# A change to a kernel

A Trainium2 kernel in raw Bass. Each change is traced through the code before it is run; then its result is given, and at the end why.

## The inputs

From the reference program:

~~~python
D_MODEL = 1024
BATCH = 1
SEQ = 256
DEPTH = 2
HEAD_DIM = 128
A_HEADS = D_MODEL // HEAD_DIM
B_HEADS = D_MODEL // HEAD_DIM
HGRN_CHUNK = 64
MOBA_BLOCK = 256
MOBA_TOPK = 3
MOBA_QCHUNK = 16
D_FF = ((8 * D_MODEL // 3 + 255) // 256) * 256
N_EXPERTS = 8
MOE_TOPK = 2
D_FF_EXPERT = 7 * D_MODEL // 2
N_A = DEPTH // 2
N_B = DEPTH - N_A
N_DENSE = (DEPTH + 1) // 2
N_MOE = DEPTH // 2
EPS = 1e-6
kernel_name = "yoco_hgrn2_moba_moe_trunk"
_drawn_inputs = setup_inputs
def setup_inputs(seed: int = 0) -> dict:
    key = jax.random.key(seed)
    ks = jax.random.split(key, 20)
    f32 = jnp.float32
    def dense(k, shape, fan_in):
        return jax.random.normal(k, shape, f32) * (fan_in ** -0.5)
    def gain(k, shape):
        return 1.0 + 0.02 * jax.random.normal(k, shape, f32)
    D = D_MODEL
    return {
        "x": jax.random.normal(ks[0], (BATCH, SEQ, D), f32),
        "attn_norm": gain(ks[1], (DEPTH, D)),
        "ffn_norm": gain(ks[2], (DEPTH, D)),
        "hgrn_w_in": dense(ks[3], (N_A, D, 4 * D), D),
        "hgrn_lb_logits": jax.random.normal(ks[4], (N_A, D), f32),
        "hgrn_out_norm": gain(ks[5], (N_A, D)),
        "hgrn_w_o": dense(ks[6], (N_A, D, D), D),
        "kv_norm": gain(ks[7], (D,)),
        "w_kv": dense(ks[8], (D, 2 * D), D),
        "moba_w_q": dense(ks[9], (N_B, D, D), D),
        "moba_w_o": dense(ks[10], (N_B, D, D), D),
        "ffn_w_gu": dense(ks[11], (N_DENSE, D, 2 * D_FF), D),
        "ffn_w_down": dense(ks[12], (N_DENSE, D_FF, D), D_FF),
        "moe_router": dense(ks[13], (N_MOE, D, N_EXPERTS), D),
        "moe_w_gu": dense(ks[14], (N_MOE, N_EXPERTS, D, 2 * D_FF_EXPERT), D),
        "moe_w_down": dense(ks[15], (N_MOE, N_EXPERTS, D_FF_EXPERT, D), D_FF_EXPERT),
        "final_norm": gain(ks[16], (D,)),
    }
def setup_inputs(seed=0):
    import zlib
    import numpy as np
    out = dict(_drawn_inputs(seed))
    spreads = {}
    factors = {}
    for name, (base, spread) in spreads.items():
        noise = np.random.default_rng([zlib.crc32(name.encode()), seed]).standard_normal(out[name].shape)
        drawn = base * np.exp(spread * noise) if base else spread * noise
        out[name] = __import__('jax').numpy.asarray(drawn.astype(out[name].dtype))
    for name, factor in factors.items():
        out[name] = (out[name] * factor).astype(out[name].dtype)
    return out
~~~

## The kernel

This version passes the check below. Parts that the changes do not touch are left out, as marked.

~~~python
from contextlib import ExitStack
import numpy as np
import concourse.bass as bass
from concourse import mybir
F32 = mybir.dt.float32
F32R = mybir.dt.float32r
I32 = mybir.dt.int32
U32 = mybir.dt.uint32
ACT = mybir.ActivationFunctionType
ALU = mybir.AluOpType
AX_X = mybir.AxisListType.X
P = 128
EPS = 1e-6
RAW_SLOTS = 6
SPLIT_SLOTS = 3
WARM = (10, 10, 4, 8, 8)
PANEL = 2048
def build_trunk(nc, x, attn_norm, ffn_norm, hgrn_w_in, hgrn_lb_logits, hgrn_out_norm, hgrn_w_o,
                kv_norm, w_kv, moba_w_q, moba_w_o, ffn_w_gu, ffn_w_down,
                moe_router, moe_w_gu, moe_w_down, final_norm, out):
    _, S, D = x.shape
    TT = S // P
    KT = D // P
    H = KT
    CH = 64
    NCH = S // CH
    F = ffn_w_down.shape[1]
    E = moe_w_gu.shape[1]
    FE = moe_w_down.shape[2]
    FG = F // 256
    EG = FE // 512
    SCALE = float(P) ** -0.5
    SLOPES = [2.0 ** (-8.0 * (h + 1) / H) for h in range(H)]
    assert hgrn_w_in.shape[0] == 1 and moba_w_q.shape[0] == 1 and S == 256 and H == 8 and TT == 2
    EXTRA = (2 * S - E) // P
    EXTRA = min(EXTRA, 2 * S // (P + 1))
    NPASS = E + EXTRA
    def halves(v):
        k = v.shape[1] // 2
        return [("k", v[:, 0:k, :]), ("k", v[:, k:2 * k, :])]
    def square(w, c0, kh):
        return halves(w[kh * 512:(kh + 1) * 512, c0:c0 + 512].rearrange("(k p) c -> p k c", p=P))
    dense = []
    for c0 in (D, D + 512, 2 * D, 2 * D + 512, 0, 512, 3 * D, 3 * D + 512):
        dense += [square(hgrn_w_in[0], c0, kh) for kh in range(2)]
    AT_WO = len(dense)
    for c0 in (0, 512):
        dense += [square(hgrn_w_o[0], c0, kh) for kh in range(2)]
    AT_FFN = len(dense)
    gu_view = ffn_w_gu[0].rearrange("(k p) (u f) -> p k u f", p=P, u=2)
    down_view = ffn_w_down[0].rearrange("(k p) c -> p k c", p=P)
    ffn_order = [("G", 0)]
    for j in range(1, FG):
        ffn_order += [("G", j), ("D", j - 1)]
    ffn_order += [("D", FG - 1)]
    ffn_panels = []
    for kind, j in ffn_order:
        if kind == "G":
            for kh in range(2):
                dense.append([("u", gu_view[:, 4 * kh:4 * kh + 4, u, j * 256:(j + 1) * 256]) for u in range(2)])
                ffn_panels.append((kind, j, kh))
        else:
            dense.append(halves(down_view[:, 2 * j:2 * j + 2, :]))
            ffn_panels.append((kind, j, 0))
    AT_Q = len(dense)
    for w, c0 in ((moba_w_q[0], 0), (w_kv, 0), (w_kv, D)):
        for c in (c0, c0 + 512):
            dense += [square(w, c, kh) for kh in range(2)]
    AT_KV = AT_Q + 4
    AT_V = AT_KV + 4
    AT_WO2 = len(dense)
    for c0 in (0, 512):
        dense += [square(moba_w_o[0], c0, kh) for kh in range(2)]
    MOE0 = len(dense)
    order = [("G", 0)]
    for j in range(1, EG):
        order += [("G", j), ("D", j - 1)]
    order += [("D", EG - 1)]
    moe_panels = [(k, j, m) for k, j in order for m in range(4 if k == "G" else 2)]
    NP = len(moe_panels)
    ffn_end = {(k, j): n + 1 for n, (k, j, _) in enumerate(ffn_panels)}
    moe_end = {(k, j): n + 1 for n, (k, j, _) in enumerate(moe_panels)}
    assert NP % RAW_SLOTS == 0 and NP % SPLIT_SLOTS == 0
    GR_IN, GR_WO = 0, 8
    GR_FFN = GR_WO + 2
    GR_Q = GR_FFN
    GR_WO2 = GR_Q + 6
    GROUPS = GR_WO2 + 2
    ctx = ExitStack()
    with ctx:
        def sb(name, shape, dt=F32):
            return ctx.enter_context(nc.sbuf_tensor(name, shape, dt))
        def sem(name):
            return ctx.enter_context(nc.semaphore(name))
        w_raw = sb("w_raw", [P, RAW_SLOTS, PANEL])
        w_hi = sb("w_hi", [P, SPLIT_SLOTS, PANEL], F32R)
        w_lo = sb("w_lo", [P, SPLIT_SLOTS, PANEL], F32R)
        h_hi = sb("h_hi", [P, KT, S], F32R)
        h_lo = sb("h_lo", [P, KT, S], F32R)
        a_hi = sb("a_hi", [P, 2, 512], F32R)
        a_lo = sb("a_lo", [P, 2, 512], F32R)
        x_res = sb("x_res", [P, TT, D])
        junk = sb("junk", [P, D])
        gu = junk[:].rearrange("p (n u f s) -> p n u f s", n=2, u=1, s=S)
        work = [sb(f"work{n}", [P, 2048]) for n in (0, 2, 3, 4, 5)]
        with nc.sbuf_tensor("work1", [P, 2048], F32) as work1, nc.sbuf_tensor("work6", [P, 2048], F32) as work6, \
                nc.sbuf_tensor("work7", [P, 2048], F32) as work7:
            work = [work[0], work1] + work[1:] + [work6, work7]
        rounded1, rounded6, rounded7 = (sb(f"rounded{n}", [P, 2048], F32R) for n in (1, 6, 7))
        qT, kT, zT, tT = work[0], work[1], work[2], work[3]
        v_tm, g_tm = work[4], work[5]
        xn = work[6]
        xn_hi, xn_lo = rounded7[:], rounded6[:]
        router_x = work[6]
        early_raw = [work[n][:] for n in (0, 2, 3, 4)]
        moe_gain = work[5][:, D:2 * D]
        final_gain = work[5][:, 0:D]
        y_hi, y_lo = rounded1[:, 0:D], rounded1[:, D:2 * D]
        bias = [work[2 + h // 5][:, 384 * (h % 5):384 * (h % 5) + 384] for h in range(H)]
        q_hi, q_lo = (w[:].rearrange("p (h s) -> p h s", h=H) for w in (rounded6, rounded7))
        probs = [work[5][:, 0:384], work[5][:, 512:896], junk[:, 0:384], junk[:, 512:896]]
        turned_p = [(work[7], work[6])[h // 5][:, 384 * (h % 5):384 * (h % 5) + 384] for h in range(H)]
        ident = sb("ident", [P, P])
        chunk_mask = sb("chunk_mask", [P, P])
        earlier = sb("earlier", [P, P])
        ones = sb("ones", [P, P])
        slot_id = sb("slot_id", [P, P])
        expert_id = sb("expert_id", [P, E])
        alibi = work[0][:, 0:3 * P]
        scan_keep = sb("scan_keep", [P, NCH, CH])
        gain_rows = sb("gain_rows", [6 * KT, P])
        gains = sb("gains", [P, 6 * KT])
        router = sb("router", [P, KT, E])
        sumsq = sb("sumsq", [P, 5, TT])
        mean_sq = sb("mean_sq", [P, 5, TT])
        std = sb("std", [P, 5, TT])
# ... lines 137 to 158 left out
        ps = ctx.enter_context(nc.psum_tensor("ps", [P, 8, 512], F32))
        CONSTS = 7
        GATES_AT = 12
# ... lines 162 to 164 left out
        hi_ready = sem("hi_ready")
        lo_ready = sem("lo_ready")
        panel_used = sem("panel_used")
        x_loaded = [sem("x_loaded0"), sem("x_loaded1")]
# ... lines 169 to 188 left out
        hi_done = sem("hi_done")
        lo_done = sem("lo_done")
        group_free = [sem("group_free0"), sem("group_free1")]
        sig_ready = sem("sig_ready")
# ... lines 193 to 252 left out
        m_gath = sem("m_gath")
        m_ghi = sem("m_ghi")
# ... lines 255 to 258 left out
        def heads(t):
            return t[:].rearrange("p (h s) -> p h s", h=H)
        def tokens(t):
            return t[:].rearrange("p (t d) -> p t d", t=TT)
        def chunks(t):
            return t[:].rearrange("p (n c) -> p n c", c=CH)
        def pair(g):
            return 4 + 2 * (g % 2)
        BEFORE_EARLY = MOE0 + SPLIT_SLOTS - 1 + RAW_SLOTS - 1
        EARLY = [MOE0 + SPLIT_SLOTS + 8 * n for n in range(len(early_raw))]
        def is_early(c, last):
            return last and c in EARLY
        def raw(c, last):
            return early_raw[EARLY.index(c)] if is_early(c, last) else w_raw[:, c % RAW_SLOTS, :]
        def landed(eng, c, passes=0, last=False):
            if is_early(c, last):
                eng.wait_ge(early_landed[EARLY.index(c)], 32)
            else:
                cycles = c // RAW_SLOTS + 1
                if last:
                    cycles -= sum(e < c and (c - e) % RAW_SLOTS == 0 for e in EARLY)
                eng.wait_ge(raw_landed[c % RAW_SLOTS], passes * (32 * (NP // RAW_SLOTS)) + 32 * cycles)
        def split_hi(act, c, passes=0, last=False):
            if last and c >= MOE0 + NP:
                return
            landed(act, c, passes, last)
            if c >= SPLIT_SLOTS:
                act.wait_ge(panel_used, passes * NP + c - SPLIT_SLOTS + 1)
            nc.scalar.activation(w_hi[:, c % SPLIT_SLOTS, :], raw(c, last), ACT.Copy).then_inc(hi_ready, 1)
        def split_lo(dve, c, passes=0, last=False):
            if last and c >= MOE0 + NP:
                return
            dve.wait_ge(hi_ready, passes * NP + c + 1)
            nc.vector.tensor_tensor(w_lo[:, c % SPLIT_SLOTS, :], raw(c, last),
                                    w_hi[:, c % SPLIT_SLOTS, :].bitcast(F32), ALU.subtract).then_inc(lo_ready, 1)
        def moe_gu(e, j, m):
            v = moe_w_gu[0, e].rearrange("(k p) (u f) -> p k u f", p=P, u=2)
            return [("u", v[:, 2 * m:2 * m + 2, u, j * 512:(j + 1) * 512]) for u in range(2)]
        def moe_down(e, j, m):
            v = moe_w_down[0, e].rearrange("(k p) c -> p k c", p=P)
            return halves(v[:, 4 * j + 2 * m:4 * j + 2 * m + 2, :])
        @block.sync
        def _(sp):
            def load(c, src, passes=0, last=False):
# ... lines 303 to 305 left out
                elif c >= RAW_SLOTS:
                    back = RAW_SLOTS
                    while is_early(c - back, last):
                        back += RAW_SLOTS
                    sp.wait_ge(lo_ready, passes * NP + c - back + 1)
                done = early_landed[EARLY.index(c)] if is_early(c, last) else raw_landed[c % RAW_SLOTS]
                for n, (cut, part) in enumerate(src):
# ... lines 313 to 323 left out
            def panel(c, e, passes, last=False):
                kind, j, m = moe_panels[c - MOE0]
                load(c, moe_gu(e, j, m) if kind == "G" else moe_down(e, j, m), passes, last)
            def expert(e, passes, last=False):
                for c in range(MOE0, MOE0 + NP):
                    if not is_early(c, last):
                        panel(c, e, passes, last)
                    if isinstance(passes, int) and c == BEFORE_EARLY:
                        for early in EARLY:
                            panel(early, E - 1, 0, True)
# ... lines 334 to 393 left out
        def _(act):
# ... lines 395 to 399 left out
            def norm_squares(n):
                for t in range(TT):
                    nc.scalar.activation(junk[:], x_res[:, t, :], ACT.Square,
                                         accum_out=sumsq[:, n, t:t + 1]).then_inc(sq_done, 1)
                    act.wait_ge(sq_done, TT * n + t + 1)
            def norm_root(n):
                act.wait_ge(ms_ready, n + 1)
                nc.scalar.activation(std[:, n, :], mean_sq[:, n, :], ACT.Sqrt).then_inc(std_ready, 1)
            def norm_stats(n):
                norm_squares(n)
                norm_root(n)
            def norm_hi(gain, tr, half, hi=h_hi):
                for b in (2 * half, 2 * half + 1):
                    act.wait_ge(tr_done, tr + b + 1)
                    for i in range(2):
                        ins = nc.scalar.activation(hi[:, 2 * b + i, :], ps[:, b, i * S:(i + 1) * S], ACT.Copy,
                                                   scale=gains[:, gain + 2 * b + i:gain + 2 * b + i + 1])
                    ins.then_inc(hi_done, 1)
            def tokens_out(c, g, i, to, norm):
                act.wait_ge(std_ready, norm + 1)
                act.wait_ge(diag_ready, norm + 1)
                act.wait_ge(panel_used, c + 1)
                for t in range(TT):
                    ins = nc.scalar.activation(tokens(to)[:, t, 512 * i:512 * i + 512], ps[:, pair(g) + t, :], ACT.Copy,
                                               scale=rstd[:, norm, t:t + 1])
                ins.then_inc(group_free[g % 2], 1)
# ... lines 426 to 437 left out
            def outputs_hi(b):
                for t in range(TT):
                    act.wait_ge(ot_done, 2 * b + t + 1)
                    for i in range(4):
                        k = 4 * b + i
                        ins = nc.scalar.activation(h_hi[:, k, t * P:(t + 1) * P], ps[:, 4 + 2 * b + t, i * P:(i + 1) * P], ACT.Copy,
                                                   scale=gains[:, GAIN_OUT + k:GAIN_OUT + k + 1])
                    ins.then_inc(ot_hi, 1)
# ... lines 446 to 521 left out
            def probabilities(h):
                act.wait_ge(max_ready, h + 1)
                p = probs[h % 4]
                for t in range(TT):
                    part = p[:, 0:P] if t == 0 else p[:, P:3 * P]
                    ins = nc.scalar.activation(part, part, ACT.Exp, bias=soft[:, h, 2 + t:3 + t], scale=SCALE,
                                               accum_out=soft[:, h, 4 + t:5 + t])
                ins.then_inc(exp_ready, 1)
            def turned_out(h):
                act.wait_ge(pt_done, h + 1)
                nc.scalar.activation(turned_p[h], ps[:, 2 + h % 2, 0:384], ACT.Copy).then_inc(pt_evac, 1)
            for c in range(AT_Q, AT_WO2):
# ... lines 534 to 541 left out
                if c in (AT_Q, AT_Q + 1):
                    act.wait_ge(lo_done, 12)
                    norm_hi(GAIN_KV, 8, c - AT_Q)
                if c in (AT_V + 1, AT_V + 3):
# ... lines 546 to 549 left out
            for h in range(H):
                act.wait_ge(ov_done, h + 1)
                nc.scalar.activation(h_hi[:, h, :], ps[:, 4 + h % 4, 0:S], ACT.Copy).then_inc(ov_hi, 1)
            split_hi(act, AT_WO2 - 1 + SPLIT_SLOTS)
            def router_tokens(half):
                for b in (2 * half, 2 * half + 1):
                    act.wait_ge(tr_done, 12 + b + 1)
                    for i in range(2):
                        k = 2 * b + i
                        ins = nc.scalar.activation(heads(router_x)[:, k, :], ps[:, b, i * S:(i + 1) * S], ACT.Copy,
                                                   scale=gains[:, GAIN_FFN1 + k:GAIN_FFN1 + k + 1])
                    ins.then_inc(hf_ready, 1)
            for c in range(AT_WO2, MOE0):
                if c == MOE0 - 2:
                    router_tokens(0)
                if c == MOE0 - 1:
                    router_tokens(1)
                    norm_root(3)
                split_hi(act, c + SPLIT_SLOTS)
            def gather_hi(passes):
                for b in range(2):
                    act.wait_ge(m_gath, 2 * passes + b + 1)
                    nc.scalar.activation(h_hi[:, 4 * b:4 * b + 4, 0:P],
                                         ps[:, (7, 2)[b], :].rearrange("p (k s) -> p k s", k=4), ACT.Copy).then_inc(m_ghi, 1)
            for t in range(TT):
# ... lines 575 to 578 left out
            def expert(p, last=False):
                def turned_hi(j):
                    act.wait_ge(m_turn, p * EG + j + 1)
                    act.wait_ge(panel_used, p * NP + MOE0 + (moe_end["D", j - 2] if j >= 2 else 0))
                    nc.scalar.activation(a_hi[:, j % 2, :], ps[:, 6, :], ACT.Copy).then_inc(m_ahi, 1)
                def gate(j, c):
                    act.wait_ge(panel_used, p * NP + MOE0 + c + 1)
                    if j >= 2:
                        act.wait_ge(m_turn, p * EG + j - 1)
                    nc.scalar.activation(junk[:, 512 * (j % 2):512 * (j % 2) + 512], ps[:, 2 * (j % 2), :],
                                         ACT.Silu).then_inc(m_silu, 1)
                for c, (kind, j, m) in enumerate(moe_panels):
                    if kind == "D" and j == EG - 2 and m == 0:
                        turned_hi(EG - 1)
                    if kind == "D" and j == EG - 1 and m == 0 and not last:
                        gather_hi(p + 1)
                    if c == NP - 1:
                        act.wait_ge(panel_used, p * NP + MOE0 + NP)
                        nc.scalar.activation(y_hi, ps[:, 4:6, :].rearrange("p b f -> p (b f)"), ACT.Copy).then_inc(m_yhi, 1)
                    if (kind, j, m) == ("G", EG - 1, 3):
                        gate(j, c)
                    split_hi(act, MOE0 + c + SPLIT_SLOTS, p, last)
                    if isinstance(p, int) and c == GATES_AT - 1:
                        act.wait_ge(gap_ready, 1)
                        nc.scalar.activation(route[:, :, 3, 0:1], route[:, :, 2, 0:1], ACT.Exp).then_inc(gate_exp, 1)
                    if kind == "G" and m == 1 and j >= 1:
                        turned_hi(j - 1)
                    if kind == "G" and m == 3:
                        if j < EG - 1:
                            gate(j, c)
                        if j == 2:
                            act.wait_ge(m_selturn, p + 1)
                            nc.scalar.activation(sel_T[:], ps[:, 7, 0:S], ACT.Copy).then_inc(m_selT, 1)
# ... lines 612 to 627 left out
        def _(dve):
            steps = [0]
            def link(ins):
                steps[0] += 1
                ins.then_inc(dve_step, 1)
                dve.wait_ge(dve_step, steps[0])
            def norm_mean(n):
                dve.wait_ge(sq_done, TT * n + TT)
                nc.vector.tensor_scalar(mean_sq[:, n, :], sumsq[:, n, :], 1.0 / D, EPS, ALU.mult, ALU.add).then_inc(ms_ready, 1)
            def norm_scale(n, ms=True):
                if ms:
                    norm_mean(n)
                dve.wait_ge(std_ready, n + 1)
                link(nc.vector.reciprocal(rstd[:, n, :], std[:, n, :]))
            def norm_row(n, bank=0, ms=True):
                norm_scale(n, ms)
                for t in range(TT):
                    ins = nc.vector.tensor_scalar(diag[:, t, :], ident[:], rstd[:, n, t:t + 1], None, ALU.mult)
                ins.then_inc(diag_ready, 1)
                dve.wait_ge(row_done, n + 1)
                nc.vector.tensor_copy(rms_row[:], ps[:, bank, 0:S]).then_inc(row_ready, 1)
                dve.wait_ge(row_ready, n + 1)
            def norm_lo(gain, done, half, hi=h_hi, lo=h_lo):
                for b in (2 * half, 2 * half + 1):
                    dve.wait_ge(hi_done, done + b + 1)
                    for i in range(2):
                        k = 2 * b + i
                        ins = nc.vector.scalar_tensor_tensor(lo[:, k, :], ps[:, b, i * S:(i + 1) * S],
                                                             gains[:, gain + k:gain + k + 1], hi[:, k, :].bitcast(F32),
                                                             ALU.mult, ALU.subtract)
                    ins.then_inc(lo_done, 1)
            def add_group(c, g, i):
                dve.wait_ge(panel_used, c + 1)
                for t in range(TT):
                    xs = x_res[:, t, 512 * i:512 * i + 512]
                    ins = nc.vector.tensor_tensor(xs, xs, ps[:, pair(g) + t, :], ALU.add)
                ins.then_inc(group_free[g % 2], 1)
            def features_out(c, g, i, to):
                dve.wait_ge(panel_used, c + 1)
                for b in range(2):
                    part = heads(to)[:, 4 * i + 2 * b:4 * i + 2 * b + 2, :]
                    ins = nc.vector.tensor_tensor(part, ps[:, pair(g) + b, :].rearrange("p (f s) -> p f s", s=S),
                                                  rms_row[:].unsqueeze(1).broadcast_to([P, 2, S]), ALU.mult)
                    if b == 0:
                        continue
                    ins.then_inc(group_free[g % 2], 1)
# ... lines 674 to 680 left out
            def by_head(a):
                return a.rearrange("p (h v) -> p h v", h=H)
            def carry(n):
                return alpha[:, :, n:n + 1].broadcast_to([P, H, P])
# ... lines 685 to 687 left out
            def keep_causal(t):
                dve.wait_ge(a_done, t + 1)
                for h in range(H):
                    ins = nc.vector.copy_predicated(tokens(tT)[:, t, h * P:(h + 1) * P], chunk_mask[:].bitcast(U32),
                                                    ps[:, 2 * t + h // 4, (h % 4) * P:(h % 4) * P + P])
                ins.then_inc(at_evac, 1)
# ... lines 694 to 754 left out
            def outputs_lo(b):
                for t in range(TT):
                    dve.wait_ge(ot_hi, 2 * b + t + 1)
                    for i in range(4):
                        k = 4 * b + i
                        ins = nc.vector.scalar_tensor_tensor(h_lo[:, k, t * P:(t + 1) * P], ps[:, 4 + 2 * b + t, i * P:(i + 1) * P],
                                                             gains[:, GAIN_OUT + k:GAIN_OUT + k + 1],
                                                             h_hi[:, k, t * P:(t + 1) * P].bitcast(F32), ALU.mult, ALU.subtract)
                    ins.then_inc(ot_lo, 1)
            for b in range(2):
# ... lines 765 to 821 left out
            def biased(h):
                p = probs[h % 4]
                dve.wait_ge(sc_done, h + 1)
                if h >= 4:
                    dve.wait_ge(pt_done, h - 3)
                for t, part in enumerate((slice(0, P), slice(P, 3 * P))):
                    ins = nc.vector.tensor_tensor_reduce(p[:, part], ps[:, h % 2, part], bias[h][:, part], 1.0, -3e38,
                                                         ALU.add, ALU.max, soft[:, h, t:t + 1])
                link(ins)
                nc.vector.tensor_scalar(soft[:, h, 2:4], soft[:, h, 0:2], -SCALE, None, ALU.mult).then_inc(max_ready, 1)
            def normalised(h):
                p = probs[h % 4]
                dve.wait_ge(exp_ready, h + 1)
                link(nc.vector.reciprocal(soft[:, h, 6:8], soft[:, h, 4:6]))
                nc.vector.tensor_scalar(p[:, 0:P], p[:, 0:P], soft[:, h, 6:7], None, ALU.mult)
                nc.vector.tensor_scalar(p[:, P:3 * P], p[:, P:3 * P], soft[:, h, 7:8], None, ALU.mult).then_inc(p_ready, 1)
# ... lines 838 to 852 left out
            for h in range(H):
                dve.wait_ge(ov_hi, h + 1)
                nc.vector.tensor_tensor(h_lo[:, h, :], ps[:, 4 + h % 4, 0:S], h_hi[:, h, :].bitcast(F32),
                                        ALU.subtract).then_inc(ov_lo, 1)
            split_lo(dve, AT_WO2 - 1 + SPLIT_SLOTS)
            for c in range(AT_WO2, MOE0):
                if c < MOE0 - 1:
                    split_lo(dve, c + SPLIT_SLOTS)
                if (c - AT_WO2) % 2 == 1:
# ... lines 862 to 897 left out
            for t in range(TT):
                dve.wait_ge(xn_rounded, t + 1)
                cols = slice(t * D, (t + 1) * D)
                nc.vector.tensor_tensor(xn_lo[:, cols], xn[:, cols], xn_hi[:, cols].bitcast(F32), ALU.subtract).then_inc(xn_split, 1)
            split_lo(dve, MOE0 - 1 + SPLIT_SLOTS)
            def gather_lo(passes):
                for b in range(2):
                    dve.wait_ge(m_ghi, 2 * passes + b + 1)
                    nc.vector.tensor_tensor(h_lo[:, 4 * b:4 * b + 4, 0:P], ps[:, (7, 2)[b], :].rearrange("p (k s) -> p k s", k=4),
                                            h_hi[:, 4 * b:4 * b + 4, 0:P].bitcast(F32), ALU.subtract).then_inc(m_glo, 1)
            gather_lo(0)
            link(nc.vector.tensor_tensor(r[:, :, 2, 1:2], r[:, :, 1, 1:2], r[:, :, 1, 0:1], ALU.subtract))
# ... lines 910 to 942 left out
            def tables_out():
                link(nc.vector.tensor_copy(info_f[:, 0:1], over[:, 1, E - 1:E]))
                nc.vector.tensor_copy(info[:], info_f[:]).then_inc(info_ready, 1)
                dve.wait_ge(info_ready, 1)
            def add_back(p, q, bank=7):
                t, i = q // 2, q % 2
                dve.wait_ge(m_scat, p * 4 + (q - 3))
                xs = x_res[:, t, 512 * i:512 * i + 512]
                nc.vector.scalar_tensor_tensor(xs, ps[:, bank, :], pass_gate[:, t, bass.ds(p, 1)], xs,
                                               ALU.mult, ALU.add).then_inc(m_add, 1)
            def expert(p, last=False):
                def turned_lo(j):
                    dve.wait_ge(m_ahi, p * EG + j + 1)
                    nc.vector.tensor_tensor(a_lo[:, j % 2, :], ps[:, 6, :], a_hi[:, j % 2, :].bitcast(F32),
                                            ALU.subtract).then_inc(m_alo, 1)
                def gated(j):
                    dve.wait_ge(m_silu, p * EG + j + 1)
                    s = junk[:, 512 * (j % 2):512 * (j % 2) + 512]
                    nc.vector.tensor_tensor(s, s, ps[:, 2 * (j % 2) + 1, :], ALU.mult).then_inc(m_act, 1)
                for c, (kind, j, m) in enumerate(moe_panels):
                    if kind == "D" and j == EG - 2 and m == 0:
                        turned_lo(EG - 1)
                    if kind == "D" and j == EG - 1 and m == 0 and not last:
                        gather_lo(p + 1)
                    if (kind, j, m) == ("G", EG - 1, 3):
                        gated(j)
                    if c == NP - 1:
                        dve.wait_ge(m_yhi, p + 1)
                        nc.vector.tensor_tensor(y_lo, ps[:, 4:6, :].rearrange("p b f -> p (b f)"), y_hi.bitcast(F32),
                                                ALU.subtract).then_inc(m_ylo, 1)
                    split_lo(dve, MOE0 + c + SPLIT_SLOTS, p, last)
                    first = isinstance(p, int)
                    if first:
                        k = (c - GATES_AT) // 6 - 1
                        if c == GATES_AT:
                            gate_tables()
                        elif (c - GATES_AT) % 6 == 0 and 0 <= k <= EXTRA:
                            extra_table(k)
                        elif c == GATES_AT + 6 * EXTRA + 8:
                            tables_out()
                    if kind == "G" and m == 1:
                        if j >= 1:
                            turned_lo(j - 1)
                        if j < 2 and not first:
                            add_back(p, 2 * j)
                    if kind == "G" and m == 3:
                        if j < 2 and not first:
                            add_back(p, 2 * j + 1)
                        if j < EG - 1:
                            gated(j)
                        if j == 3 and not last:
                            dve.wait_ge(m_selturn, p + 1)
                            for t in range(TT):
                                ins = nc.vector.tensor_scalar(sel[:, t, :], slot_id[:], pass_rank[:, t, bass.ds(p + 2, 1)], None,
                                                              ALU.is_equal)
                            ins.then_inc(m_sel, 1)
# ... lines 999 to 1011 left out
                nc.vector.tensor_scalar(mean_sq[:, 4, t:t + 1], sumsq[:, 4, t:t + 1], 1.0 / D, EPS, ALU.mult, ALU.add).then_inc(ms_ready, 1)
                dve.wait_ge(std_ready, 5 + t)
                link(nc.vector.reciprocal(rstd[:, 4, t:t + 1], std[:, 4, t:t + 1]))
                for cols in (slice(0, D // 2), slice(D // 2, D)):
                    nc.vector.scalar_tensor_tensor(tokens(xn)[:, t, cols], x_res[:, t, cols], rstd[:, 4, t:t + 1],
                                                   final_gain[:, cols], ALU.mult, ALU.mult).then_inc(out_ready, 1)
        @block.tensor
        def _(pe):
            def product(out_ap, lhs, rhs, start, stop, share=False):
                (lh, ll), (rh, rl) = lhs, rhs
                nc.tensor.matmul(out_ap, lh, rh, start=start, stop=False, skip_group_check=share)
                nc.tensor.matmul(out_ap, lh, rl, start=False, stop=False, skip_group_check=share)
                return nc.tensor.matmul(out_ap, ll, rh, start=False, stop=stop, skip_group_check=share)
            def weights(c, a, n):
                s = c % SPLIT_SLOTS
                return w_hi[:, s, a:a + n], w_lo[:, s, a:a + n]
            def acts(k, t0, n):
                return h_hi[:, k, t0:t0 + n], h_lo[:, k, t0:t0 + n]
            def feature_panel(c, g, kh, middle=None, ops=(h_hi, h_lo), at=1):
                pe.wait_ge(lo_ready, c + 1)
                for k in range(4):
                    for f in range(4):
                        o = ps[:, pair(g) + f // 2, (f % 2) * S:(f % 2) * S + S]
                        ins = product(o, weights(c, k * 512 + f * P, P), tuple(a[:, 4 * kh + k, :] for a in ops),
                                      start=(kh == 0 and k == 0 and f % 2 == 0), stop=(kh == 1 and k == 3), share=True)
                    if k == at and middle:
                        middle()
                ins.then_inc(panel_used, 1)
            def token_panel(c, g, kh, middle=None):
                pe.wait_ge(lo_ready, c + 1)
                for k in range(4):
                    for t in range(TT):
                        ins = product(ps[:, pair(g) + t, :], acts(4 * kh + k, t * P, P), weights(c, k * 512, 512),
                                      start=(kh == 0 and k == 0), stop=(kh == 1 and k == 3))
                    if k == 1 and middle:
                        middle()
                ins.then_inc(panel_used, 1)
            def keep_clock(n, w, x):
                for _ in range(n):
                    nc.tensor.matmul(ps[:, 6, 0:x.shape[1]], w, x, start=True, stop=True)
            def group_begins(g):
                if g >= 2:
                    pe.wait_ge(group_free[g % 2], g // 2)
            def turn_tokens(half):
                for b in (2 * half, 2 * half + 1):
                    for i in range(2):
                        for t in range(TT):
                            k = 2 * b + i
                            ins = nc.tensor.transpose(ps[:, b, i * S + t * P:i * S + (t + 1) * P],
                                                      x_res[:, t, k * P:(k + 1) * P], ident[:])
                    ins.then_inc(tr_done, 1)
            def spread_rms(n, bank=0):
                pe.wait_ge(diag_ready, n + 1)
                for t in range(TT):
                    ins = nc.tensor.matmul(ps[:, bank, t * P:(t + 1) * P], ones[:], diag[:, t, :], start=True, stop=True)
                ins.then_inc(row_done, 1)
            pe.wait_ge(consts, 2)
            keep_clock(WARM[0], ident[:], ident[:])
            pe.wait_ge(x_loaded[0], 16)
            turn_tokens(0)
            pe.wait_ge(attn_gains_loaded, 16)
            nc.tensor.transpose(ps[:, 7, 0:2 * KT], gain_rows[0:2 * KT, :], ident[0:2 * KT, 0:2 * KT]).then_inc(gains_turned, 1)
            pe.wait_ge(x_loaded[1], 16)
            turn_tokens(1)
            keep_clock(WARM[1], ident[:], ident[:])
            pe.wait_ge(gains_ready, 1)
            pe.wait_ge(gains_loaded, 48)
            nc.tensor.transpose(ps[:, 7, 0:6 * KT], gain_rows[:], ident[0:6 * KT, 0:6 * KT]).then_inc(gains_turned, 1)
            def qh(h, a, n):
                return heads(qT)[:, h, a:a + n]
            def kh_(h, a, n):
                return heads(kT)[:, h, a:a + n]
            def vh(t, h, a=0, n=P):
                return tokens(v_tm)[a:a + n, t, h * P:(h + 1) * P]
            def turn_k(t):
                for b in range(2):
                    if t:
                        pe.wait_ge(kt_evac, b + 1)
                    for h in range(4 * b, 4 * b + 4):
                        ins = nc.tensor.transpose(ps[:, b, (h % 4) * P:(h % 4) * P + P], kh_(h, t * P, P), ident[:])
                    ins.then_inc(kt_done, 1)
            def scores(t):
                for h in range(H):
                    ins = nc.tensor.matmul(ps[:, 2 * t + h // 4, (h % 4) * P:(h % 4) * P + P], kh_(h, t * P, P), qh(h, t * P, P),
                                           start=True, stop=True)
                ins.then_inc(a_done, 1)
            def sums(n):
                t, a = n // 2, CH * (n % 2)
                if n:
                    if n == 1:
                        pe.wait_ge(s_ready, 1)
                    else:
                        pe.wait_ge(u_free, n - 1)
                pe.wait_ge(kt_evac, 2 * t + 2)
                for h in range(H):
                    ins = nc.tensor.matmul(ps[:, 2 + h // 4, (h % 4) * P:(h % 4) * P + P],
                                           tokens(zT)[a:a + CH, t, h * P:(h + 1) * P], vh(t, h, a, CH), start=True, stop=True)
                ins.then_inc(u_done, 1)
            def outputs(t):
                pe.wait_ge(at_evac, t + 1)
                pe.wait_ge(s_ready, 1 if t == 0 else 3)
                states = [work[6][:, 0:D], work[6][:, D:2 * D], work[7][:, 0:D]]
                for h in range(H):
                    bank, cols = 2 * t + h // 4, slice((h % 4) * P, (h % 4) * P + P)
                    ins = nc.tensor.matmul(ps[:, bank, cols], tokens(tT)[:, t, h * P:(h + 1) * P], vh(t, h),
                                           start=(h % 4 == 0), stop=True, skip_group_check=True)
                    for half in range(2):
                        n = 2 * t + half
                        if n:
                            ins = nc.tensor.matmul(ps[CH * half:CH * half + CH, bank, cols],
                                                   qh(h, n * CH, CH), states[n - 1][:, h * P:(h + 1) * P],
                                                   start=False, stop=True, skip_group_check=True)
                ins.then_inc(o_done, 1)
            for g in range(8):
                group_begins(g)
                for kh in range(2):
                    c = 2 * g + kh
                    if g == 0:
                        pe.wait_ge(lo_done, 2 * kh + 2)
                    (token_panel if g in (2, 3, 6, 7) else feature_panel)(c, g, kh)
                    if c == 0:
                        pe.wait_ge(lo_done, 4)
                        spread_rms(0)
                    if c == 1:
                        pe.wait_ge(gains_ready, 2)
                        pe.wait_ge(consts, CONSTS)
                    if c == 10:
                        pe.wait_ge(k_ready, 1)
                        pe.wait_ge(row_ready, 1)
                        turn_k(0)
                    if c == 11:
                        pe.wait_ge(group_free[1], 2)
                        sums(0)
                        turn_k(1)
                    if c == 12:
                        sums(1)
                    if c == 13:
                        sums(2)
                        pe.wait_ge(q_ready, 2)
                        pe.wait_ge(kt_evac, 4)
                        scores(0)
                    if c == 14:
                        pe.wait_ge(u_free, 2)
                        scores(1)
                        outputs(0)
                        outputs(1)
            def turn_outputs(b):
                pe.wait_ge(group_free[b], 4)
                for t in range(TT):
                    pe.wait_ge(on_ready, 2 * b + t + 1)
                    for i in range(4):
                        k = 4 * b + i
                        ins = nc.tensor.transpose(ps[:, 4 + 2 * b + t, i * P:(i + 1) * P], tokens(kT)[:, t, k * P:(k + 1) * P], ident[:])
                    ins.then_inc(ot_done, 1)
            def next_half(i):
                pe.wait_ge(group_free[i], (GR_WO + i) // 2 + 1)
                turn_tokens(i)
            turn_outputs(0)
            for i in range(2):
                for kh in range(2):
                    if i == 0:
                        pe.wait_ge(ot_lo, 2 * kh + 2)
                    token_panel(AT_WO + 2 * i + kh, GR_WO + i, kh, (lambda: turn_outputs(1)) if (i, kh) == (0, 0) else None)
                    if i == 1 and kh == 0:
                        next_half(0)
            for n, (kind, j, m) in enumerate(ffn_panels):
                c = AT_FFN + n
                if kind == "G":
                    if m == 0 and j < 2:
                        group_begins(GR_FFN + j)
                    elif m == 0:
                        pe.wait_ge(act_ready, j - 1)
                    if j == 0:
                        pe.wait_ge(lo_done, 4 + 2 * m + 2)
                    pe.wait_ge(lo_ready, c + 1)
                    for k in range(4):
                        for f in range(2):
                            for u in range(2):
                                o = ps[:, pair(GR_FFN + j) + f, u * S:(u + 1) * S]
                                ins = product(o, weights(c, k * 512 + u * 256 + f * P, P), acts(4 * m + k, 0, S),
                                              start=(m == 0 and k == 0 and u == 0), stop=(m == 1 and k == 3), share=True)
                        if (j, m, k) == (0, 0, 1):
                            next_half(1)
                    ins.then_inc(panel_used, 1)
                    if j == 0 and m == 1:
                        spread_rms(1)
                else:
                    pe.wait_ge(alo_ready, j + 1)
                    pe.wait_ge(lo_ready, c + 1)
                    if j == 0:
                        pe.wait_ge(row_ready, 2)
                    for i in range(2):
                        for k in range(2):
                            for t in range(TT):
                                at = k * S + t * P
                                ins = product(ps[:, 2 * i + t, :], (a_hi[:, j % 2, at:at + P], a_lo[:, j % 2, at:at + P]),
                                              weights(c, k * D + i * 512, 512),
                                              start=(j == 0 and k == 0), stop=(j == FG - 1 and k == 1))
                            if j == FG - 1 and (i, k) == (1, 0):
                                pe.wait_ge(x_added, 2)
                                turn_tokens(0)
                        if j == FG - 1 and i == 0:
                            ins.then_inc(down_half, 1)
                    ins.then_inc(panel_used, 1)
            def attn_scores(h):
                if h >= 2:
                    pe.wait_ge(max_ready, h - 1)
                nc.tensor.matmul(ps[:, h % 2, 0:P], qh(h, 0, P), kh_(h, 0, P), start=True, stop=True)
                nc.tensor.matmul(ps[:, h % 2, P:3 * P], qh(h, P, P), kh_(h, 0, S), start=True, stop=True).then_inc(sc_done, 1)
            def turn_p(h):
                pe.wait_ge(p_ready, h + 1)
                if h >= 2:
                    pe.wait_ge(pt_evac, h - 1)
                for at in range(0, 3 * P, P):
                    ins = nc.tensor.transpose(ps[:, 2 + h % 2, at:at + P], probs[h % 4][:, at:at + P], ident[:])
                ins.then_inc(pt_done, 1)
            def second_half():
                pe.wait_ge(x_added, 4)
                turn_tokens(1)
            for g in range(GR_Q, GR_WO2):
                group_begins(g)
                if g == GR_Q + 1:
                    pe.wait_ge(row_ready, 3)
                for kh in range(2):
                    c = AT_Q + 2 * (g - GR_Q) + kh
                    if g in (GR_Q, GR_Q + 2):
                        pe.wait_ge(lo_done, (8 if g == GR_Q else 12) + 2 * kh + 2)
                    if g < GR_Q + 2:
                        middle = {AT_Q: second_half, AT_Q + 1: lambda: spread_rms(2, pair(GR_Q + 1))}.get(c)
                        feature_panel(c, g, kh, middle, (q_hi, q_lo), 1 if c == AT_Q else 2)
                    elif c < AT_V:
                        feature_panel(c, g, kh)
                    else:
                        token_panel(c, g, kh)
                    if c >= AT_V:
                        turn_p(2 * (c - AT_V))
                        turn_p(2 * (c - AT_V) + 1)
                    if AT_V - 2 <= c < AT_WO2 - 2:
                        h = 2 * (c - AT_V) + 4
                        if h == 0:
                            pe.wait_ge(group_free[0], GR_Q // 2 + 2)
                            pe.wait_ge(group_free[1], GR_Q // 2 + 1)
                        if h == 4:
                            pe.wait_ge(group_free[1], GR_Q // 2 + 2)
                        attn_scores(h)
                        attn_scores(h + 1)
            pe.wait_ge(group_free[0], (GR_WO2 + 1) // 2)
            pe.wait_ge(group_free[1], GR_WO2 // 2)
            for h in range(H):
                pe.wait_ge(pt_evac, h + 1)
                if h >= 4:
                    pe.wait_ge(ov_lo, h - 3)
                nc.tensor.matmul(ps[:, 4 + h % 4, 0:S], vh(0, h), turned_p[h][:, 0:S], start=True, stop=False, skip_group_check=True)
                nc.tensor.matmul(ps[:, 4 + h % 4, P:S], vh(1, h), turned_p[h][:, S:3 * P], start=False, stop=True,
                                 skip_group_check=True).then_inc(ov_done, 1)
            def logits(half):
                if half == 0:
                    pe.wait_ge(late_loaded, 32)
                pe.wait_ge(hf_ready, 2 * half + 2)
                for t in range(TT):
                    for k in range(4 * half, 4 * half + 4):
                        ins = nc.tensor.matmul(ps[:, 4 + t, 0:E], heads(router_x)[:, k, t * P:(t + 1) * P], router[:, k, :],
                                               start=(k == 0), stop=(k == KT - 1))
                if half == 1:
                    ins.then_inc(logits_done, 1)
            for i in range(2):
                for kh in range(2):
                    middle = (lambda: logits(0)) if (i, kh) == (1, 1) else None
                    if i == 0:
                        pe.wait_ge(ov_lo, 6 + 2 * kh)
                    token_panel(AT_WO2 + 2 * i + kh, GR_WO2 + i, kh, middle)
                    if i == 1 and kh == 0:
                        pe.wait_ge(group_free[GR_WO2 % 2], GR_WO2 // 2 + 1)
                        turn_tokens(0)
            pe.wait_ge(group_free[(GR_WO2 + 1) % 2], (GR_WO2 + 1) // 2 + 1)
            turn_tokens(1)
            idle = (h_hi[:, 0, 0:P], w_hi[:, MOE0 % SPLIT_SLOTS, 0:512])
            keep_clock(WARM[2], *idle)
            logits(1)
            keep_clock(WARM[3], *idle)
            pe.wait_ge(picked, 1)
            nc.tensor.matmul(ps[:, 5, 0:E], earlier[:], route[:, 0, 7, :], start=True, stop=True)
            nc.tensor.matmul(ps[:, 5, E:2 * E], ones[:], route[:, 0, 7, :], start=True, stop=False)
            nc.tensor.matmul(ps[:, 5, E:2 * E], earlier[:], route[:, 1, 7, :], start=False, stop=True)
            nc.tensor.matmul(ps[:, 5, 2 * E:3 * E], ones[:], route[:, 0, 7, :], start=True, stop=False)
            nc.tensor.matmul(ps[:, 5, 2 * E:3 * E], ones[:], route[:, 1, 7, :], start=False, stop=True).then_inc(ranks_done, 1)
            keep_clock(WARM[4], *idle)
            def gather(passes):
                pe.wait_ge(m_sel, passes + 1)
                for part, xs, ready in ((0, xn_hi, xn_rounded), (1, xn_lo, xn_split)):
                    pe.wait_ge(ready, TT)
                    for b in range(2):
                        for i in range(4):
                            for t in range(TT):
                                at = t * D + (4 * b + i) * P
                                ins = nc.tensor.matmul(ps[:, (7, 2)[b], i * P:(i + 1) * P], xs[:, at:at + P], sel[:, t, :],
                                                       start=(part == 0 and i == 0 and t == 0), stop=(part == 1 and t == TT - 1),
                                                       skip_group_check=True)
                        if part == 1:
                            ins.then_inc(m_gath, 1)
            def scatter(p, q, bank=7):
                t, i = q // 2, q % 2
                if q and bank == 7:
                    pe.wait_ge(m_add, p * 4 + (q - 4))
                for part, y, ready in ((0, y_hi, m_yhi), (1, y_lo, m_ylo)):
                    pe.wait_ge(ready, p)
                    ins = nc.tensor.matmul(ps[:, bank, :], sel_T[:, t * P:(t + 1) * P], y[:, 512 * i:512 * i + 512],
                                           start=(part == 0), stop=(part == 1))
                ins.then_inc(m_scat, 1)
            gather(0)
            def expert(p, last=False):
                def turn(j):
                    pe.wait_ge(m_act, p * EG + j + 1)
                    if j:
                        pe.wait_ge(m_alo, p * EG + j)
                    for i in range(4):
                        ins = nc.tensor.transpose(ps[:, 6, i * P:(i + 1) * P],
                                                  junk[:, 512 * (j % 2) + i * P:512 * (j % 2) + (i + 1) * P], ident[:])
                    ins.then_inc(m_turn, 1)
                pe.wait_ge(m_glo, p * 2 + 2)
                for c, (kind, j, m) in enumerate(moe_panels):
                    first = isinstance(p, int)
                    if kind == "D" and j == EG - 2 and m == 1:
                        turn(EG - 1)
                    if kind == "D" and j == EG - 1 and m == 0 and not last:
                        pe.wait_ge(m_selT, p + 1)
                        gather(p + 1)
                    if kind == "G" and m == 0 and j >= 2:
                        pe.wait_ge(m_act, p * EG + j - 1)
                    if kind == "D" and m == 0:
                        pe.wait_ge(m_alo, p * EG + j + 1)
                        if j == 0 and not first:
                            pe.wait_ge(m_ylo, p)
                    pe.wait_ge(lo_ready, p * NP + MOE0 + c + 1)
                    for k in range(2):
                        if kind == "G":
                            lhs = acts(2 * m + k, 0, P)
                            start, stop = (m == 0 and k == 0), (m == 3 and k == 1)
                        else:
                            i0 = (2 * m + k) * P
                            lhs = (a_hi[:, j % 2, i0:i0 + P], a_lo[:, j % 2, i0:i0 + P])
                            start, stop = (j == 0 and m == 0 and k == 0), (j == EG - 1 and m == 1 and k == 1)
                        for i in range(2):
                            bank = 2 * (j % 2) + i if kind == "G" else 4 + i
                            ins = product(ps[:, bank, :], lhs, weights(MOE0 + c, k * 1024 + i * 512, 512), start=start, stop=stop)
                    ins.then_inc(panel_used, 1)
                    if kind == "G" and m == 1:
                        if j >= 1:
                            turn(j - 1)
                        if j < 2 and not first:
                            scatter(p, 2 * j)
                    if kind == "G" and m == 3:
                        if j < 2 and not first:
                            scatter(p, 2 * j + 1)
                        if j == 2:
                            if first:
                                pe.wait_ge(m_glo, 1)
                            else:
                                pe.wait_ge(m_add, p * 4)
                            for t in range(TT):
                                ins = nc.tensor.transpose(ps[:, 7, t * P:(t + 1) * P], sel_f[:, t, :], ident[:])
                            ins.then_inc(m_selturn, 1)
            expert(0)
            with pe.Fori(1, E - 1) as p:
                expert(p)
            pe.wait_ge(info_ready, 1)
            extra = pe.value_load(info[0:1, 0:1], min_val=0, max_val=EXTRA)
            with pe.If(extra > 0):
                with pe.Fori(0, extra) as i:
                    expert(i + (E - 1))
            expert(extra + (E - 1), last=True)
            pe.wait_ge(m_selT, extra + E)
            for q in range(4):
                scatter(extra + E, q, bank=q)
_INS = ["x", "attn_norm", "ffn_norm", "hgrn_w_in", "hgrn_lb_logits", "hgrn_out_norm", "hgrn_w_o", "kv_norm",
        "w_kv", "moba_w_q", "moba_w_o", "ffn_w_gu", "ffn_w_down", "moe_router", "moe_w_gu", "moe_w_down", "final_norm"]
def kernel(**inputs):
    import concourse.bacc as bacc
    from concourse.bass_utils import run_bass_kernel_spmd
    nc = bacc.Bacc("TRN2", target_bir_lowering=False, num_devices=1)
    arrays, args = {}, []
    for name in _INS:
        a = np.ascontiguousarray(inputs[name])
        arrays[f"in_{name}"] = a
        args.append(nc.dram_tensor(f"in_{name}", a.shape, mybir.dt.from_np(a.dtype), kind="ExternalInput").ap())
    x = inputs["x"]
    args.append(nc.dram_tensor("out_0", x.shape, mybir.dt.from_np(np.dtype(x.dtype)), kind="ExternalOutput").ap())
    build_trunk(nc, *args)
    r = run_bass_kernel_spmd(nc, [arrays], core_ids=[0])
    return r.results[0]["out_0"]
~~~

## The check

Each version is built for the chip and then run in the instruction-level simulator with its race detector on. The run must end, and the outputs must be finite and agree with the reference within bounds. A version can fail by a data race, a semaphore race, a deadlock, NaN or inf, wrong values, a read of memory that it has not written, or a refusal by the build. The simulator fills memory that was never written with NaN and refuses most reads of bytes that still belong to an earlier tile.

## Change 1, to the kernel above

~~~diff
--- before.py
+++ after.py
@@ -13,7 +13,7 @@
 EPS = 1e-6
 RAW_SLOTS = 6
 SPLIT_SLOTS = 3
-WARM = (10, 10, 4, 8, 8)
+WARM = (6, 12, 4, 8, 8, 4)
 PANEL = 2048
 def build_trunk(nc, x, attn_norm, ffn_norm, hgrn_w_in, hgrn_lb_logits, hgrn_out_norm, hgrn_w_o,
                 kv_norm, w_kv, moba_w_q, moba_w_o, ffn_w_gu, ffn_w_down,
@@ -1129,10 +1129,8 @@
                     if g == 0:
                         pe.wait_ge(lo_done, 2 * kh + 2)
                     (token_panel if g in (2, 3, 6, 7) else feature_panel)(c, g, kh)
-                    if c == 0:
-                        pe.wait_ge(lo_done, 4)
+                    if c == 1:
                         spread_rms(0)
-                    if c == 1:
                         pe.wait_ge(gains_ready, 2)
                         pe.wait_ge(consts, CONSTS)
                     if c == 10:
@@ -1319,6 +1317,7 @@
                                            start=(part == 0), stop=(part == 1))
                 ins.then_inc(m_scat, 1)
             gather(0)
+            keep_clock(WARM[5], *idle)
             def expert(p, last=False):
                 def turn(j):
                     pe.wait_ge(m_act, p * EG + j + 1)
~~~

### Trace

1. The diff, in order.
   - `WARM` becomes `(6, 12, 4, 8, 8, 4)`. `WARM[0]` falls from 10 to 6, `WARM[1]` rises from 10 to 12, and there is a sixth entry.
   - In the `g` loop, `spread_rms(0)` moves from after panel 0 to after panel 1. The explicit `pe.wait_ge(lo_done, 4)` goes. It touches bank 0, `diag`, `row_done`.
   - After `gather(0)`, `keep_clock(WARM[5], *idle)` is added: four matmuls into `ps[:, 6, 0:512]`, reading `h_hi[:, 0, 0:P]` and `w_hi[:, MOE0 % SPLIT_SLOTS, 0:512]`.

2. Warm-up counts. `keep_clock(WARM[0], ident[:], ident[:])` comes after `pe.wait_ge(consts, 2)`, as does the second call. Each is `start=True` into bank 6, columns 0:128. The first real user of bank 6 is group 1, `pair(1)` = 6, later on the same engine. Nothing printed reads the dummy product, and no semaphore counts it. The counts are harmless.

3. Does the dropped `lo_done` wait expose bank 0? `spread_rms(0)` overwrites `ps[:, 0, 0:256]`, which `norm_hi` and `norm_lo` read for features 0 and 1. With g = 0, kh = 1, the loop executes `pe.wait_ge(lo_done, 2 * kh + 2)`, which is 4, before panel 1. The moved call follows that panel. Each `norm_lo` increment follows `hi_done` for its bank, so both readers of bank 0 have finished. Closed by the kh = 1 wait.

4. Can the later `row_done` close a cycle? DVE's `norm_row(0)` waits for `row_done` 1, while PE panel 1 now needs `lo_ready` 2 first. If `split_lo(1)` stood after `norm_row(0)` on DVE, that would be a deadlock. The DVE preamble is left out. With `SPLIT_SLOTS = 3`, panels 0 to 2 need no `panel_used`, so they can be split ahead; later loops call `split_lo(c + SPLIT_SLOTS)`, consistent with three primed panels. Panel 1 also needs `lo_done` 4, already demanded before `spread_rms(0)` in the old order. The printed lines show no cycle, but the hidden order leaves a small residual risk.

5. Consumers of the row: `features_out` for group 0 needs `rms_row` and `panel_used` 2. PE posts `row_done` right after panel 1, then waits for `gains_ready` 2 and `consts`. Group 2 waits for `group_free[0]` 1, after the spread. Whether something behind `gains_ready` 2 depends on DVE finishing `norm_row(0)` no longer matters for PE, since the spread precedes that wait.

6. New `keep_clock`, output side. Bank 6 was last a token bank of group 17 (`GR_WO2` = 16, so `pair(17)` = 6). Before `idle` PE waits for `group_free[1]` 9+, so DVE has drained it. The next writer is `turn(0)`, on PE. `gather_hi(0)` and `gather_lo(0)` read banks 7 and 2, not 6. Operand shapes are 128 by 128 and 128 by 512, one bank, both F32R. Output side is clean.

7. New `keep_clock`, `w_hi` side. Slot `MOE0 % 3` holds panel MOE0. Its next writer is `split_hi` of MOE0 + 3, which waits for `panel_used` MOE0 + 1. PE posts that in `expert(0)`, after the dummies. Matmuls complete in program order per the Trainium skill's TensorE page, so this overwrite is ordered.

8. New `keep_clock`, `h_hi` side. Who next writes `h_hi[:, 0, 0:P]`? `gather_hi(0)`: `act.wait_ge(m_gath, 2 * passes + b + 1)` then an activation into `h_hi[:, 4 * b:4 * b + 4, 0:P]`. For b = 0 that is k = 0 to 3, columns 0:128, the exact dummy operand. The call itself sits in left-out lines, but `gather_lo(0)` needs `m_ghi` and `expert(0)` needs `m_glo` 2, so it must run.

9. Is that write ordered after the dummies? `m_gath` reaches 1 on the last part-1 matmul of b = 0, inside `gather(0)`. PE then does b = 1 and the four dummies with no wait between. ACT is released at that increment and may write while the dummies read. PE's next wait, `pe.wait_ge(m_glo, p * 2 + 2)`, stands after them. No edge runs either way. The architecture page says engines run in parallel and synchronise only through semaphores.

10. Do the earlier uses share this? The `WARM[2]` to `WARM[4]` calls precede `gather(0)` on PE, so the `m_gath` increment follows their reads. Only the fifth use lies past the increment.

11. Weighing: the unordered PE read and ACT write of `h_hi[:, 0, 0:P]` exists on every schedule. The dummy product is discarded, so values would stay right, but the race detector is on. The deadlock of step 4 is only possible and rests on unseen lines. The forecast is a data race at the added `keep_clock`.

Verdict before the run: it fails with a data race (chance of passing: 4 in 100).

### Result

The version failed with a data race.

~~~text
RaceCondition: Single-core race (core 0)
WRITE(h_hi) without proper synchronization with prior op READ(h_hi) which is PE instruction #2903, but this WRITE is only synchronized with PE instructions through #2891.
Prior Instruction I-8171 :  PE Matmult out=[dt.float32@ps_set+3072:[[4096, 128], [1, 512]]] in=[dt.float32r@w_hi_set:[[6144, 128], [1, 512]], dt.float32r@h_hi_set:[[2048, 128], [1, 128]]] start_tensor_calc=True stop_tensor_calc=True tile_size=(128, 128) tile_position=(0, 0) 
Current Instruction I-2286 : ACT Activation wait:S[m_gath]>=1 out=[dt.float32r@h_hi_set:[[2048, 128], [256, 4], [1, 128]]] in=[dt.float32@ps_set+3584:[[4096, 128], [1, 512]], 0, 1, 0] func=ActivationFunctionType.Copy  update:S[m_ghi]++1
~~~

## Trying a fix

Steps 8 and 9 found this: PE #2903 is the fourth dummy reading `h_hi[:, 0, 0:P]`; ACT I-2286 is `gather_hi(0)`, synchronised only through #2891. Eight second-half matmuls and four dummies separate them. A repair needs operand columns `gather_hi` never writes.

~~~diff
--- before.py
+++ after.py
@@ -1284,5 +1284,5 @@
             pe.wait_ge(group_free[(GR_WO2 + 1) % 2], (GR_WO2 + 1) // 2 + 1)
             turn_tokens(1)
-            idle = (h_hi[:, 0, 0:P], w_hi[:, MOE0 % SPLIT_SLOTS, 0:512])
+            idle = (h_hi[:, KT - 1, P:S], w_hi[:, MOE0 % SPLIT_SLOTS, 0:512])
             keep_clock(WARM[2], *idle)
             logits(1)
~~~

`gather_hi` writes columns 0:P of each feature block, so its last address ends before `h_hi[:, KT - 1, P:S]` begins. Those columns were written for head 7, and PE waited for `ov_lo` 8 before the output projection. Shapes, bank 6 and the `w_hi` slot stay as traced. The failing run reached `gather_hi(0)`, so the early deadlock of step 4 looks excluded; a second, hidden fault remains a small risk. Chance of passing: 94 in 100.

The patched version passed the check.

The run confirms that the race is gone and that no other fault shows; the patched version was not run on a chip. The patch cures it: all four `idle` uses read columns `gather_hi` leaves alone, and no printed overlap is lost.

"A repair needs operand columns" is too strong: moving the dummies before `gather(0)` would also do. "before the output projection": `ov_lo` 8 precedes its second panel, the first waits for 6. "four dummies separate them" counts #2903 itself: eight matmuls and three dummies lie between #2891 and #2903. The printed lines do not show whether a left-out line writes the new columns while the dummies read them; for the check, the run settles it.

## Why change 1 failed

Here ACT's write in `gather_hi(0)` is ordered after PE only through #2891, the matmul whose `m_gath` increment released it, and the added dummies come after that matmul; the message's "only synchronized with PE instructions through" states this. The passing kernel was protected because its `WARM[2]` to `WARM[4]` calls precede `gather(0)` on PE.

On a chip likely only the checker objects (not run): the dummy product in bank 6 is read by nothing printed before `turn(0)` overwrites it.

The trace in hindsight. The forecast was right. Step 9 decided it. Step 8 inferred `gather_hi(0)` from `m_ghi` and `m_glo` although the call is left out; the message prints that activation.

Step 10 is false in "Only the fifth use lies past the increment": `idle` is used with `WARM[2]`, `WARM[3]`, `WARM[4]` and `WARM[5]`, so it is the fourth use. Step 6 is false in "Bank 6 was last a token bank of group 17": the three earlier `idle` calls wrote bank 6 after it, on PE, so its conclusion holds. Step 3 is false in "for features 0 and 1": columns 0:256 of bank 0 hold only k = 0, and k = 1 lies in columns 256:512; its conclusion holds. Step 5 is false in "no longer matters": in the old order the spread, after panel 0, also preceded the `gains_ready` 2 wait.

Step 4 rested on the left-out DVE preamble. The patched version keeps the moved `spread_rms(0)` and ran to the end, which settles that doubt for the check.

To carry over. When an instruction, even a dummy matmul, is placed after a semaphore increment, check for each operand it reads whether that increment already releases another engine to overwrite those bytes, even if the same operands were safe in calls before the increment.
